# A change to a kernel

A Trainium2 kernel in raw Bass. Each change is traced through the code before it is run; then its result is given, and at the end why.

## The inputs

From the reference program:

~~~python
D_MODEL = 1024
BATCH = 1
SEQ = 512
DEPTH = 1
GRID_W = 64
CTX_LEN = 256
N_Q_HEADS = 8
N_KV_HEADS = 2
HEAD_DIM = 64
GROUP = N_Q_HEADS // N_KV_HEADS
ATTN_DIM = N_Q_HEADS * HEAD_DIM
KV_DIM = N_KV_HEADS * HEAD_DIM
CONV_DIM = D_MODEL - ATTN_DIM
MIX_DIM = ATTN_DIM + CONV_DIM
CONV_K = 3
OFF_K = ATTN_DIM
OFF_V = OFF_K + KV_DIM
OFF_B = OFF_V + KV_DIM
OFF_C = OFF_B + CONV_DIM
OFF_U = OFF_C + CONV_DIM
MIX_IN_DIM = OFF_U + CONV_DIM
D_FF = 2816
N_MOD = 9
ROPE_THETA = 10000.0
Q_BLOCK = 128
ATTN_SCALE = HEAD_DIM ** -0.5
EPS = 1e-6
D_MIX = D_MODEL
RET_HEADS = 4
RET_WIDTH = D_MIX // 2
RET_DK = RET_WIDTH // RET_HEADS
RET_DV = RET_WIDTH // RET_HEADS
GLA_HEADS = 4
GLA_WIDTH = D_MIX - RET_WIDTH
GLA_DV = GLA_WIDTH // GLA_HEADS
GLA_DK = GLA_DV // 2
GLA_RANK = 16
GLA_GATE_NORM = 16.0
CHUNK = 64
ROPE_BASE = 10000.0
N_KEYS = 128
N_EXPERTS = N_KEYS * N_KEYS
PEER_HEADS = 8
PEER_TOPK = 16
PEER_DQ = 256
PEER_BLOCK = 128
N_MOD_2 = 6
IN_COLS = sum(IN_SIZES)
def setup_inputs(seed=0):
    out = dict(first_inputs(seed))
    for name, value in second_inputs(seed + 1).items():
        if name != "x":
            out[name + "_2"] = value
    return out
def setup_inputs(seed=0):
    import zlib
    import numpy as np
    out = dict(_drawn_inputs(seed))
    spreads = {}
    factors = {'norm_ffn1': 4.836,
     'q_norm': 8.0,
     'k_norm': 8.0,
     'attn_out_norm': 3.888,
     'conv_out_norm': 3.896,
     'norm_ffn2': 5.283,
     'norm1_w_2': 5.11,
     'norm2_w_2': 4.561,
     'gla_gk_bias_f_2': 7.121,
     'gla_gk_bias_b_2': 7.716,
     'norm_f_w_2': 2.837}
    for name, (base, spread) in spreads.items():
        noise = np.random.default_rng([zlib.crc32(name.encode()), seed]).standard_normal(out[name].shape)
        drawn = base * np.exp(spread * noise) if base else spread * noise
        out[name] = __import__('jax').numpy.asarray(drawn.astype(out[name].dtype))
    for name, factor in factors.items():
        out[name] = (out[name] * factor).astype(out[name].dtype)
    return out
~~~

## The kernel

This version passes the check below. Parts that the changes do not touch are left out, as marked.

~~~python
from contextlib import ExitStack
import concourse.bass as bass
import numpy as np
from concourse import mybir
F32 = mybir.dt.float32
F32R = mybir.dt.float32r
U32 = mybir.dt.uint32
I32 = mybir.dt.int32
ALU = mybir.AluOpType
ACT = mybir.ActivationFunctionType
AX_X = mybir.AxisListType.X
ds = bass.ds
P = 128
# ... lines 14 to 17 left out
TC = T + C
HALF = TC // 2
# ... lines 20 to 22 left out
W_RING = 4
# ... lines 24 to 39 left out
RET_SCALE = 128 ** -0.5
# ... lines 41 to 45 left out
SLOTS = PEER_H * PEER_K
N_HEADS = 4 * PEER_H
N_PICKS = N_HEADS * PEER_K
BATCH = 4
SEARCH_PARTS = 14
CREDIT = 2
UNIT = {}
_at = 0
for _name, _n in (("tokens", 6), ("ffn1_in", 44), ("ffn1_out", 8), ("q", 4), ("k", 1), ("v", 1), ("gb", 4), ("vT", 1),
# ... lines 55 to 64 stand in the diff
                       ("ffn1_out", [UNIT["ffn1_out"] + q // 3 for q in range(OUT_TILES)]),
                       ("mix_in", [UNIT[n] + t for n, m in (("q", 4), ("k", 1), ("v", 1), ("gb", 4), ("gc", 4), ("u", 4)) for t in range(m)]),
                       ("mix_out", [UNIT["mix_out"] + t for t in range(KD)]),
                       ("ffn2_in", [UNIT["ffn2_in"] + f // 2 for f in range(2 * FT)]),
                       ("ffn2_out", [UNIT["ffn2_out"] + q // 3 for q in range(OUT_TILES)]),
                       ("proj", [UNIT[n] + t for n, m in (("rq", range(4)), ("rk", range(4)), ("rv", BY_FEATURE), ("rg", range(4)), ("gq", range(2)),
                                                          ("gk", range(2)), ("gv", BY_FEATURE), ("gg", range(4)), ("lr", range(1))) for t in m]),
                       ("w_out", [UNIT["w_out"] + t for t in range(KD)]),
                       ("peer_q", [UNIT["peer_q"] + t for t in range(2 * PEER_H)])):
    TILE_OF[_stage] = len(TILE_END)
    TILE_END += [u + 1 for u in _units]
N_TILES = len(TILE_END)
TILE_FREE = [0] * W_RING + TILE_END[:-W_RING]
CHUNK_USED, SHORT_TILES = {}, []
for _n, _stage in enumerate(("ffn1_out", "ffn2_out")):
    for _q in range(OUT_TILES):
        if _q % 3 == 2:
            SHORT_TILES.append(TILE_OF[_stage] + _q)
        else:
            CHUNK_USED[TILE_OF[_stage] + _q] = 2 * KD * _n + _q // 3 * 2 + _q % 3 + 1
ROWS = {}
_at = 0
for _name, _n in (("c", 8), ("c_ctx", 8), ("norm_ffn1", 8), ("norm_mix", 8), ("attn_out_norm", 4),
                  ("conv_out_norm", 4), ("norm_ffn2", 8), ("final_norm", 8), ("c_2", 8), ("c_ctx_2", 8),
                  ("norm1_w_2", 8), ("norm2_w_2", 8), ("norm_f_w_2", 8), ("conv_w", 12),
                  ("q_norm", 1), ("k_norm", 1), ("gla_gk_bias_f_2", 2), ("gla_gk_bias_b_2", 2)):
# ... lines 91 to 109 left out
def constants():
    t = np.zeros((P, N_CONST), np.float32)
    def put(name, value):
        at, n = CONST[name]
# ... lines 114 to 118 left out
    pairs, halves = np.zeros((P, P)), np.zeros((P, P))
    pairs[p[0::2] + 1, p[0::2]], pairs[p[0::2], p[0::2] + 1] = -1.0, 1.0
    halves[p[:64] + 64, p[:64]], halves[p[:64], p[:64] + 64] = -1.0, 1.0
    put("swap_pairs", pairs)
    put("swap_halves", halves)
# ... lines 124 to 163 left out
def build(nc, a, out):
    with ExitStack() as ctx:
# ... lines 166 to 174 left out
        acc = pb("acc", [P, 4, 512])
# ... lines 176 to 189 left out
        squares, squares_parts = sb_split("squares", 2 * TC)
# ... lines 191 to 195 left out
        gkup = sb("gkup", 2 * 256, parts=32)
# ... lines 197 to 201 left out
        def v_(name, j=0, n=1):
            at = ROWS[name][0] + j
            return vec[:, at:at + n]
# ... lines 205 to 218 left out
        sq = squares[:, :].rearrange("p (s t) -> p s t", s=2)
# ... lines 220 to 257 left out
        lr = modw[0:32, 2 * T:2 * T + TC]
        dist, cos_halves, sin_halves = hi(0, N_DIST), hi(1152, T), hi(1664, T)
        DX, DC = hi(3072, 2, N_DX), hi(4864, 2, N_DC)
        la = hi(6144, 2 * 2, TC).rearrange("p (d a) t -> p d a t", d=2)
        retP = hi(9216, 2, T)
# ... lines 263 to 294 left out
        w_loaded = [sem(f"w_loaded{i}") for i in range(W_RING)]
# ... lines 296 to 301 left out
        acc_ready = sem("acc_ready")
        acc_free = [sem(f"acc_free{i}") for i in range(2)]
        rows_zeroed, vec_turned, vec_ready, cond_ready = sem("rows_zeroed"), sem("vec_turned"), sem("vec_ready"), sem("cond_ready")
        sq_ready, sq_used, rstd_ready = sem("sq_ready"), sem("sq_used"), sem("rstd_ready")
# ... lines 306 to 315 left out
        decay_abs, decay_exp, la_ready, ln_ready = sem("decay_abs"), sem("decay_exp"), sem("la_ready"), sem("ln_ready")
# ... lines 317 to 340 left out
        def emptied(eng, u):
            eng.wait_ge(acc_free[u % 2], u // 2 + CREDIT)
        @block.tensor
        def _(pe):
# ... lines 345 to 347 left out
            def begin(u):
                pe.wait_ge(acc_free[u % 2], u // 2 + 1)
                return 2 * (u % 2)
            def product(o, w, x, k, last):
                return nc.tensor.matmul(o, w, x, start=(k == 0), stop=(k == last))
            def stat_tile(j, tiles, t, weights, only=None):
                pe.wait_ge(sq_ready, n.sq + 1)
# ... lines 355 to 362 left out
                mm.then_inc(sq_used, 1)
# ... lines 364 to 394 left out
            def to_features(u, src):
# ... lines 396 to 399 left out
                mm.then_inc(acc_ready, 1)
# ... lines 401 to 421 left out
            def ffn_in(name, width, halves, h_before, mods=False):
# ... lines 423 to 425 left out
                def step(i, blk):
                    for q in range(units):
                        sub, hf = q // halves, q % halves
                        u0 = base + q
                        b = 2 * (u0 % 2)
                        pe.wait_ge(acc_free[u0 % 2], i * halves + (u0 // 2 + 1))
# ... lines 432 to 440 left out
                        mm.then_inc(acc_ready, 1)
# ... lines 442 to 451 left out
            def ffn_out(name, width, high, low, ff_before, between):
                for j in range(KD):
                    b = begin(UNIT[name] + j)
                    for c, (first, stop) in enumerate(CHUNKS):
# ... lines 456 to 463 left out
                        mm.then_inc(chunk_used if c < 2 else acc_ready, 1)
# ... lines 465 to 473 left out
            def feature_tile(u, s, high, low, width=T, halves=1, cols=P, arriving=None, order=range(KD)):
# ... lines 475 to 482 left out
                mm.then_inc(acc_ready, 1)
            def to_tokens(u, features):
# ... lines 485 to 487 left out
                mm.then_inc(acc_ready, 1)
# ... lines 489 to 504 left out
            for t in range(5):
# ... lines 506 to 508 left out
                nc.tensor.matmul(acc[:, b, :], c_("swap_pairs"), qT[:, t, :] if t < 4 else kT[:, 0:T],
                                 start=True, stop=True).then_inc(acc_ready, 1)
            pe.wait_ge(copied, 5)
            for kv in range(KV_HEADS):
# ... lines 513 to 516 left out
                mm.then_inc(acc_ready, 1)
# ... lines 518 to 521 left out
            def scores(u):
# ... lines 523 to 527 left out
                for hf in range(2):
                    mm = nc.tensor.matmul(acc[:, b + hf, 0:HALF], qT[rows, h // 2, t * P:(t + 1) * P],
                                          kdup[rows, h // 4, hf * HALF:(hf + 1) * HALF], start=True, stop=True)
                mm.then_inc(acc_ready, 1)
# ... lines 532 to 558 left out
            for t in range(KD):
                feature_tile(UNIT["mix_out"] + t, TILE_OF["mix_out"] + t, mix_hir, mixTr,
# ... lines 561 to 576 left out
            s = TILE_OF["proj"]
            def both(name, s):
                for c in range(4 + 1):
                    if c < 4:
                        feature_tile(UNIT[name] + BY_FEATURE[c], s + c, hi768r, lo768r, HALF, 2)
                    if c >= 1:
                        emptied(pe, UNIT[name] + BY_FEATURE[c - 1])
                        to_tokens(UNIT[name] + BY_TOKEN[c - 1], sq[:, (c - 1) % 2, :])
            for t in range(4):
                feature_tile(UNIT["rq"] + t, s + t, hi768r, lo768r, arriving=(h_ready, 24) if t == 0 else None)
            for t in range(4):
                feature_tile(UNIT["rk"] + t, s + 4 + t, hi768r, lo768r, HALF, 2)
# ... lines 589 to 592 left out
                feature_tile(UNIT["gq"] + t, s + 16 + t, hi768r, lo768r)
            for t in range(2):
                feature_tile(UNIT["gk"] + t, s + 18 + t, hi768r, lo768r, HALF, 2)
            both("gv", s + 20)
            for t in range(4):
                feature_tile(UNIT["gg"] + t, s + 24 + t, hi768r, lo768r)
            feature_tile(UNIT["lr"], s + 28, hi768r, lo768r, HALF, 2, 32)
            for t in range(8):
                src = rq[:, t, :] if t < 4 else rk[:, t - 4, 0:T]
# ... lines 602 to 630 stand in the diff
                    ret_outputs(u - 1)
            for h in range(4):
                stat(1, T, c_("mean128"))
            banks = [mod_ps[:, :], misc[:, :], sums[:, 0, :], sums[:, 1, :]]
            pe.wait_ge(rstd_ready, n.job)
            pe.wait_ge(o_copied, 12)
            for d in range(2):
                base = UNIT[f"gla{d}"]
                for pr in range(2):
                    pe.wait_ge(gla_kd, 2 * d + pr + 1)
                    b = begin(base + pr)
# ... lines 642 to 644 left out
                    mm.then_inc(acc_ready, 1)
                emptied(pe, base)
                emptied(pe, base + 1)
                b = begin(base + 2)
# ... lines 649 to 654 left out
                mm.then_inc(acc_ready, 1)
                for pr in range(2):
                    b = begin(base + 3 + pr)
# ... lines 658 to 664 left out
                    mm.then_inc(acc_ready, 1)
                def gla_out(h):
                    emptied(pe, base + 5 + h)
# ... lines 668 to 677 left out
                for h in range(4):
                    b = begin(base + 5 + h)
# ... lines 680 to 682 left out
                    mm.then_inc(acc_ready, 1)
                    if h == 0:
                        pe.wait_ge(gla_states, 12 * (d + 1))
                        emptied(pe, base + 3)
                        emptied(pe, base + 4)
# ... lines 688 to 693 left out
            for t in range(KD):
                feature_tile(UNIT["w_out"] + t, TILE_OF["w_out"] + t, y_hir, yTr, arriving=(y_ready, 8) if t == 0 else None)
            stat(KD, T, c_("mean1024"))
            for t in range(2 * PEER_H):
                feature_tile(UNIT["peer_q"] + t, TILE_OF["peer_q"] + t, hi512r, lo512r, arriving=(h_ready, 32) if t == 0 else None)
            pe.wait_ge(keys_loaded, 32)
            for g in range(2):
                b = begin(UNIT["keys"] + g)
                for j in range(8):
                    mm = nc.tensor.transpose(acc[:, b + j // 4, (j % 4) * P:(j % 4 + 1) * P], knat[:, 8 * g + j, :], ident)
                mm.then_inc(acc_ready, 1)
            emptied(pe, UNIT["keys"])
            emptied(pe, UNIT["keys"] + 1)
            for u in range(8):
# ... lines 708 to 712 left out
                mm.then_inc(acc_ready, 1)
            for t in range(4):
# ... lines 715 to 719 left out
                mm.then_inc(acc_ready, 1)
            for t in range(4):
# ... lines 722 to 724 left out
                mm.then_inc(acc_ready, 1)
            pe.wait_ge(rowsrc_ready, 16)
            for w in range(2):
# ... lines 728 to 731 left out
                mm.then_inc(acc_ready, 1)
# ... lines 733 to 746 left out
        def _(act):
            n = Tally()
            def link(ins):
                n.step += 1
                ins.then_inc(act_step, 1)
                act.wait_ge(act_step, n.step)
            def run(o, i, func, **kw):
                return nc.scalar.activation(o, i, func, **kw)
            def unit(u):
                act.wait_ge(acc_ready, u + 1)
                return 2 * (u % 2)
            def wide(b, cols=1024):
                return acc[:, b:b + 2, :].rearrange("p a n -> p (a n)")[:, 0:cols]
            def halves(o):
                return o.rearrange("p (a t) -> p a t", a=2)
            def stat(tiles, t, source, used=0, meanwhile=(), only=None):
                for j in range(tiles):
                    x1 = source(j)
                    if n.sq >= 2:
                        act.wait_ge(sq_used, n.sq - 1 if only is None else n.sq)
                    run(sq[:, n.sq % 2 if only is None else only, 0:t], x1, ACT.Square).then_inc(sq_ready, 1)
# ... lines 768 to 770 left out
                act.wait_ge(sq_used, n.sq)
# ... lines 772 to 775 left out
                run(rstd[:, 0:t], logs[:, 0:t], ACT.Exp, scale=-0.5).then_inc(rstd_ready, 1)
# ... lines 777 to 784 left out
            def high_part(s, turn=0):
                act.wait_ge(w_loaded[s % W_RING], turn * 16 + (s // W_RING + 1) * 16)
                cols, blocks = 32 if s == TILE_OF["w_out"] - 1 else P, 6 if isinstance(turn, int) and s + turn * W_RING in SHORT_TILES else KD
                run(Whir[:, s % W_RING, 0:blocks, 0:cols], Wlo[:, s % W_RING, 0:blocks, 0:cols], ACT.Copy).then_inc(w_high, 1)
# ... lines 789 to 792 left out
            def high_of(dst, src, j):
                run(dst[:, j, :], src[:, j, :], ACT.Copy).then_inc(y_high, 1)
# ... lines 795 to 799 left out
            def silus(name, width, halves, mods=False):
                base, s0, units = UNIT[name], TILE_OF[name], 2 * halves
                def step(i, w=None):
                    for q in range(units):
                        u0 = base + q
                        act.wait_ge(acc_ready, i * units + (u0 + 1))
                        run(sg[:, u0 % 2, 0:width], acc[:, 2 * (u0 % 2), 0:width], ACT.Silu).then_inc(silu_ready, 1)
# ... lines 807 to 832 left out
            for name in ("q_norm", "k_norm"):
                for hf in range(2):
                    at = ROWS[name][0]
                    act.dma_start(rows1[at:at + 1, hf * 64:(hf + 1) * 64], a[name]).then_inc(vec_loaded, 16)
# ... lines 837 to 841 left out
            act.dma_start(gkup[0:16, 0:256], a["gla_gk_up_f_2"][0]).then_inc(vec_loaded, 16)
            act.dma_start(gkup[16:32, 256:512], a["gla_gk_up_b_2"][0]).then_inc(vec_loaded, 16)
            mod_load(a["w_ada"], FIRST_GROUPS, 0, None)
            for r in range(1, 6, 2):
                u = UNIT["tokens"] + r
                b = unit(u)
                run(x_[:, :, r * P:(r + 1) * P], wide(b).rearrange("p (j t) -> p j t", j=KD), ACT.Copy).then_inc(acc_free[u % 2], 1)
            act.wait_ge(vec_ready, 1)
            for blk, pair in enumerate((("c", "c_ctx"), ("c_2", "c_ctx_2"))):
                for w, name in enumerate(pair):
                    run(cnd[:, blk, :, w], v_(name, 0, KD), ACT.Silu).then_inc(cond_ready, 1)
# ... lines 853 to 856 left out
            run(dec[:, 16:24], dec[:, 8:16], ACT.Exp, scale=-1.0).then_inc(decay_exp, 1)
# ... lines 858 to 861 left out
            def ff_parts(name, first, ff, high):
                for f in range(FT):
                    for u in range(first + f * len(high[f]), first + (f + 1) * len(high[f])):
                        emptied(act, u)
                    if name == "ffn2_out" and f == 0 or name == "ffn1_out" and f == 2:
                        act.wait_ge(acc_ready, UNIT[name])
# ... lines 868 to 888 left out
            def take(name, t, o, func=ACT.Copy, cols=T):
# ... lines 890 to 892 left out
                run(o, src, func).then_inc(acc_free[u % 2], 1)
# ... lines 894 to 904 left out
            run(vtok, wide(b, 6 * P).rearrange("p (r n) -> p r n", r=6), ACT.Copy).then_inc(acc_free[u % 2], 1)
# ... lines 906 to 922 left out
            for step in range(32 + 4):
                if step < 32:
# ... lines 925 to 928 left out
                    b = unit(u)
                    run(halves(prob[:, step % 3, :]), acc[:, b:b + 2, 0:HALF], ACT.Exp, scale=HD ** -0.5,
                        bias=small[:, step % 2:step % 2 + 1], accum_out=small[:, 2 + step % 2:3 + step % 2]).then_inc(exp_ready, 1)
                if 3 <= step < 35:
# ... lines 933 to 936 left out
                    run(probT[:, (u // 4) % 2, 0:3, (u % 4) * P:(u % 4 + 1) * P],
                        sums[:, 0, 0:HALF].rearrange("p (r n) -> p r n", r=3), ACT.Copy).then_inc(probT_act, 1)
                if step >= 7 and (step - 7) % 4 == 0 or step == 35:
# ... lines 940 to 942 left out
                    run(mixT[rows, h // 2, :], misc[rows, :], ACT.Copy).then_inc(o_copied, 1)
# ... lines 944 to 953 left out
            def behind(name):
                s = TILE_OF[name]
                for j in range(KD - W_RING):
                    ahead(s + j)
                stat(KD, T, lambda j: updated(name, j, T), meanwhile=range(s + KD, s + KD + W_RING))
# ... lines 959 to 963 left out
            def renormed(j):
                act.wait_ge(x1_ready, j + 1)
                emptied(act, UNIT["tokens2"])
                emptied(act, UNIT["tokens2"] + 1)
                return x_[:, j, :]
            s0 = TILE_OF["proj"]
            stat(KD, TC, renormed, meanwhile=range(s0, s0 + W_RING))
            shift(3, hi768r, lo768, ADA_TILES, TC, 3)
            def both(name, s, dst):
                for c in range(4 + 1):
                    if c < 4:
                        ahead(s + c)
                    if c >= 1:
                        u = UNIT[name] + BY_TOKEN[c - 1]
                        b = unit(u)
                        run(dst[:, :, (c - 1) * P:c * P], wide(b, 6 * P).rearrange("p (r n) -> p r n", r=6),
# ... lines 980 to 983 left out
            for t in range(4):
                take("rk", t, halves(rk[:, t, :]), cols=TC)
# ... lines 986 to 989 left out
                ahead(s0 + 12 + t)
            for t in range(2):
                take("gq", t, gq[:, t, :])
                ahead(s0 + 16 + t)
            for t in range(2):
                take("gk", t, halves(gk[:, t, :]), cols=TC)
                ahead(s0 + 18 + t)
            both("gv", s0 + 20, gv)
            for t in range(4):
# ... lines 999 to 1015 stand in the diff
            for h in range(4):
                act.wait_ge(dist_arg, h + 1)
                if h:
                    act.wait_ge(dist_done, h)
                run(DX[:, h % 2, :], DX[:, h % 2, :], ACT.Exp)
# ... lines 1021 to 1026 stand in the diff
            for h in range(4):
                def head(j, h=h):
                    act.wait_ge(o_copied, 9 + h)
                    return rq[:, h, :]
                stat(1, T, head, 13 + h)
            for d in range(2):
                base = UNIT[f"gla{d}"]
                e = (gE if d == 0 else gkd)[:, :, 0:T]
                g = (gG if d == 0 else gE)[:, :, 0:T]
                act.wait_ge(gla_arg, 2 * d + 1)
                run(gla_decay,
                    gG[:, :, 0:T].rearrange("p a (c i) -> p a c i", i=CHUNK)[:, :, :, CHUNK - 1],
                    ACT.Exp, scale=1.0 / GATE_NORM)
                if d:
                    act.wait_ge(acc_ready, UNIT["gla0"] + 2)
                run(e, g, ACT.Exp, scale=1.0 / GATE_NORM).then_inc(gla_exp, 1)
                act.wait_ge(gla_qk, 6 * d + 4)
                run(e, g, ACT.Exp, scale=-1.0 / GATE_NORM).then_inc(gla_exp, 1)
                act.wait_ge(gla_arg, 2 * d + 2)
                run(gE, gE, ACT.Exp, scale=1.0 / GATE_NORM).then_inc(gla_exp, 1)
                for pr in range(2):
                    u = base + pr
                    b = unit(u)
                    run(gkd_tok[:, :, pr * P:(pr + 1) * P], wide(b, 6 * P).rearrange("p (r n) -> p r n", r=6),
                        ACT.Copy).then_inc(acc_free[u % 2], 1)
            banks = [mod_ps[:, :], misc[:, :], sums[:, 0, :], sums[:, 1, :]]
            for h in range(4):
                act.wait_ge(gla_o, 4 + h + 1)
                run(og[:, h, :], banks[h], ACT.Copy).then_inc(o_copied, 1)
# ... lines 1056 to 1067 left out
            behind("w_out")
            shift(4, hi512r, lo512, ADA_TILES + 3 * KD, T, 3)
            for t in range(16):
                if t % 2 == 0:
                    take("peer_q", t, pq[:, t, :])
                ahead(TILE_OF["peer_q"] + t)
            for u0 in range(8):
                u = UNIT["peer_s"] + u0
                b = unit(u)
                run(s_all[:, u0 // 2, 1024 * (u0 % 2):1024 * (u0 % 2) + 1024], wide(b), ACT.Copy).then_inc(acc_free[u % 2], 1)
            for name, dst in (("xb", xb), ("xtok", xtok)):
                for t in range(4):
                    u = UNIT[name] + t
                    b = unit(u)
                    run(dst[:, t, :], wide(b), ACT.Copy).then_inc(acc_free[u % 2], 1)
            for w, dst in enumerate((g2row, nfrow)):
                u = UNIT["rows"] + w
                b = unit(u)
                run(dst, wide(b), ACT.Copy).then_inc(acc_free[u % 2], 1)
            def softmax_exp(i):
                act.wait_ge(top_ready, i + 1)
                run(p_exp, p_top, ACT.Exp, bias=p_neg, accum_out=p_sum).then_inc(p_exp_ready, 1)
            def expert_weights(i, b):
# ... lines 1091 to 1093 left out
                run(p_act[:, part], p_dot[:, part], ACT.Gelu).then_inc(gelu_ready, 1)
                act.wait_ge(weights_ready, first // BATCH + 1)
                for n in range(first, first + BATCH):
                    if n >= N_DIAG:
                        act.wait_ge(up_used, n - N_DIAG + 1)
                    run(diag[n % N_DIAG], ident, ACT.Copy, scale=p_w[:, n % PEER_K:n % PEER_K + 1]).then_inc(diag_ready, 1)
            def final_std(t):
                act.wait_ge(ssq_ready, t + 1)
                run(p_std, p_ssq, ACT.Sqrt, scale=1.0 / D, bias=c_("eps")).then_inc(fstd_ready, 1)
# ... lines 1103 to 1114 left out
        def _(dve):
            n = Tally()
            V = nc.vector
            def link(ins):
                n.step += 1
                ins.then_inc(dve_step, 1)
                dve.wait_ge(dve_step, n.step)
            def unit(u):
                dve.wait_ge(acc_ready, u + 1)
                return 2 * (u % 2)
            def free(ins, u):
                ins.then_inc(acc_free[u % 2], 1)
            def wide(b, cols=1024):
                return acc[:, b:b + 2, :].rearrange("p a n -> p (a n)")[:, 0:cols]
            def halves(o):
                return o.rearrange("p (a t) -> p a t", a=2)
# ... lines 1131 to 1133 left out
            def scale(norm, high, low, part, t, tile):
                kinds = ((0, 0, T), (1, T, TC))[:1 if t == T else 2]
                for j in range(KD + 1):
                    if j < KD:
                        for c, lo, up_to in kinds:
                            ins = V.scalar_tensor_tensor(low[:, j, lo:up_to], x_[:, j, lo:up_to], gain[:, norm, j, c:c + 1], rstd[:, lo:up_to],
                                                         ALU.mult, ALU.mult)
                        ins.then_inc(h_scaled, 1)
                    if j >= 1:
                        dve.wait_ge(h_high, 8 * norm + j)
                        for c, lo, up_to in kinds:
                            ins = V.scalar_tensor_tensor(part[:, j - 1, lo:up_to], low[:, j - 1, lo:up_to],
                                                         mod[:, tile + j - 1, c:c + 1], high[:, j - 1, lo:up_to], ALU.add, ALU.subtract)
                        ins.then_inc(h_ready, 1)
            def low_of(part, y, high, j, count):
                dve.wait_ge(y_high, count)
                V.tensor_tensor(part[:, j, :], y[:, j, :], high[:, j, :], ALU.subtract).then_inc(y_ready, 1)
            def modulation(stage, first, last, gain_of, half_of):
# ... lines 1152 to 1155 left out
                for norm, name, tile in gain_of:
                    ins = V.scalar_tensor_tensor(gain[:, norm], mod[:, tile:tile + KD, :], 1.0,
# ... lines 1158 to 1165 left out
            def swiglu(name, width, sides, done, mods=False):
                units, base = 2 * sides, UNIT[name]
                def step(i):
                    for q in range(units):
                        u0 = base + q
                        sub, hf = q // sides, q % sides
# ... lines 1172 to 1179 left out
            def ff_parts(ff, high, low, before):
                for f in range(FT):
                    dve.wait_ge(ff_high, before + f + 1)
                    width = ff.shape[2] // len(high[f])
                    for hf, part in enumerate(high[f]):
                        at = slice(hf * width, (hf + 1) * width)
                        ins = V.tensor_tensor(low[:, f, at], ff[:, f, at], part, ALU.subtract)
                    ins.then_inc(ff_ready, 1)
            def residual(name, sides, ffn, mods=False):
                for j in range(KD):
# ... lines 1190 to 1192 left out
                    for kind, lo, hi_, bank, at in parts:
                        x1 = x_[:, j, lo:hi_]
                        ins = V.scalar_tensor_tensor(x1, acc[:, b + bank, at:at + hi_ - lo], hgate[:, ffn, j, kind:kind + 1], x1,
# ... lines 1196 to 1199 left out
            V.memset(gkup[:, :], 0.0).then_inc(rows_zeroed, 1)
# ... lines 1201 to 1253 left out
            def rope(u, dst, cos, sin, before):
# ... lines 1255 to 1259 left out
                V.tensor_tensor(dst, dst, tmp[:, 0:T], ALU.add).then_inc(copied, 1)
# ... lines 1261 to 1263 left out
            for t in range(4):
                y = mixT[:, 4 + t, :]
                emptied(dve, UNIT["gb"] + t)
                link(V.tensor_scalar(y, cu[:, t, 0:T], v_("conv_w", t), None, ALU.mult))
                for tap in (1, 2):
                    link(V.scalar_tensor_tensor(y, cu[:, t, tap:tap + T], v_("conv_w", tap * 4 + t), y, ALU.mult, ALU.add))
                V.tensor_tensor(y, y, gb[:, t, :], ALU.mult).then_inc(conv_ready, 1)
            def branch_norm(first, name):
                stat()
                for t in range(4):
                    y = mixT[:, first + t, :]
                    V.scalar_tensor_tensor(y, y, v_(name, t), rstd[:, 0:T], ALU.mult, ALU.mult).then_inc(normed, 1)
            branch_norm(4, "conv_out_norm")
            for step in range(32 + 3):
                if 1 <= step < 33:
# ... lines 1279 to 1281 left out
                    free(V.reciprocal(inv, small[:, 2 + u % 2:3 + u % 2]), UNIT["scores"] + u)
                    emptied(dve, UNIT["scores"] + u)
                    V.tensor_scalar(prob[:, u % 3, :], prob[:, u % 3, :], inv, None, ALU.mult).then_inc(prob_ready, 1)
                if step < 32:
                    b = unit(UNIT["scores"] + step)
                    top = small[:, 8 + step % 2:9 + step % 2]
                    link(V.tensor_reduce(top, acc[:, b:b + 2, 0:HALF], mybir.AxisListType.XY, ALU.max))
                    V.tensor_scalar(small[:, step % 2:step % 2 + 1], top, -HD ** -0.5, None, ALU.mult).then_inc(negmax_ready, 1)
                if step >= 3:
# ... lines 1291 to 1294 left out
                    V.tensor_copy(probT[:, (u // 4) % 2, 3:6, (u % 4) * P:(u % 4 + 1) * P],
                                  sums[:, 1, 0:HALF].rearrange("p (r n) -> p r n", r=3)).then_inc(probT_dve, 1)
# ... lines 1297 to 1301 left out
            def gated_residual(name, gate_tile):
                for j in range(KD):
                    u = UNIT[name] + j
                    b = unit(u)
                    free(V.scalar_tensor_tensor(x_[:, j, 0:T], acc[:, b, :], mod[:, gate_tile + j, 0:1], x_[:, j, 0:T],
                                                ALU.mult, ALU.add), u)
            gated_residual("mix_out", 5 * KD)
            stat()
            scale(2, hi512r, lo512, lo512r, T, 6 * KD)
# ... lines 1311 to 1315 left out
            for r in range(2):
                u = UNIT["tokens2"] + r
                b = unit(u)
                free(V.tensor_copy(x_[:, :, T + r * P:T + (r + 1) * P], wide(b).rearrange("p (j t) -> p j t", j=KD)), u)
            stat()
            for j in range(KD):
                V.scalar_tensor_tensor(x_[:, j, 0:T], x_[:, j, 0:T], v_("final_norm", j), rstd[:, 0:T],
                                       ALU.mult, ALU.mult).then_inc(x1_ready, 1)
            stat()
            scale(3, hi768r, lo768, lo768r, TC, ADA_TILES)
            def take(name, t, o, src):
                u = UNIT[name] + t
                b = unit(u)
                free(V.tensor_copy(o, src(b)), u)
            for name in ("rv", "gv"):
                for c in range(4):
                    take(name, BY_FEATURE[c], halves(sq[:, c % 2, :]), lambda b: acc[:, b:b + 2, 0:HALF])
            take("lr", 0, halves(lr), lambda b: acc[0:32, b:b + 2, 0:HALF])
# ... lines 1334 to 1348 stand in the diff
                V.scalar_tensor_tensor(x1, dist[:, 0:N_DX], dec[:, 8 + h:9 + h], x1,
                                       ALU.mult, ALU.min).then_inc(dist_arg, 1)
            dve.wait_ge(dist_loaded, 16)
            distances(0)
            distances(1)
            for h in range(4):
                dve.wait_ge(dist_exp, h + 1)
                V.tensor_tensor(DX[:, h % 2, 384:384 + P], DX[:, h % 2, 384:384 + P], ident, ALU.add)
                V.tensor_tensor(DC[:, h % 2, :], DC[:, h % 2, :], sq[:, 1, 0:N_DC], ALU.add).then_inc(dist_done, 1)
# ... lines 1358 to 1371 stand in the diff
                V.tensor_tensor(gate, gate, o, ALU.mult).then_inc(normed, 1)
            for h in range(4):
                head_norm(rq[:, h, :], yT[:, h, :])
            def chunks(x1):
                return x1.rearrange("p (c i) -> p c i", i=CHUNK)
            dve.wait_ge(o_ready, 8 + 24)
            for d in range(2):
                base = UNIT[f"gla{d}"]
                for pr in range(2):
                    ins = V.tensor_tensor_scan(gG[:, pr, :], c_("chunk_reset"), la[:, d, pr, :], 0.0, ALU.mult, ALU.add)
# ... lines 1382 to 1384 left out
                else:
                    link(ins)
                    for pr in range(2):
                        G4 = chunks(gG[:, pr, 0:T])
                        ins = V.tensor_tensor(chunks(gE[:, pr, 0:T]), G4[:, :, CHUNK - 1:CHUNK].to_broadcast([P, NCH, CHUNK]), G4, ALU.subtract)
                    link(ins)
                    for pr in range(2):
                        ins = V.tensor_tensor(gE[:, pr, 0:T], gE[:, pr, 0:T], la[:, d, pr, 0:T], ALU.add)
# ... lines 1393 to 1403 left out
                for pr in range(2):
                    if d == 0:
                        G4 = chunks(gG[:, pr, 0:T])
                        V.tensor_tensor(chunks(gE[:, pr, 0:T]), G4[:, :, CHUNK - 1:CHUNK].to_broadcast([P, NCH, CHUNK]), G4, ALU.subtract)
                        ins = V.tensor_tensor(gE[:, pr, T:TC], gG[:, pr, TC - 1:TC].to_broadcast([P, C]), gG[:, pr, T:TC], ALU.subtract)
                    else:
                        ins = V.tensor_tensor(gE[:, pr, :], gG[:, pr, :], la[:, d, pr, :], ALU.subtract)
# ... lines 1411 to 1414 left out
                link(V.memset(gP[:, :, :], 0.0))
                u = base + 2
                b = unit(u)
                order = list(range(NCH)) if d == 0 else list(range(NCH - 1, -1, -1))
                free(V.tensor_copy(gS[:, :, order[0], :], acc[:, b, 0:2 * P].rearrange("p (a v) -> p a v", a=2)), u)
                emptied(dve, u)
                for pr in range(2):
                    u = base + 3 + pr
                    b = unit(u)
                    for i in range(NCH - 1):
                        c = order[i]
                        ins = V.scalar_tensor_tensor(gS[:, pr, order[i + 1], :], gS[:, pr, c, :], gla_decay[:, pr, c:c + 1],
                                                     acc[:, b + c % 2, (c // 2) * P:(c // 2 + 1) * P], ALU.mult, ALU.add)
# ... lines 1428 to 1430 left out
                        else:
                            free(ins, u)
                mask = c_(("causal_f", "causal_b")[d]).bitcast(I32).unsqueeze(1).to_broadcast([P, 4, P])
                for h in range(4):
                    u = base + 5 + h
                    b = unit(u)
                    if h >= 2:
                        dve.wait_ge(gla_o, 4 * d + h - 1)
                    free(V.copy_predicated(gP[:, h % 2, :].rearrange("p (r n) -> p r n", r=4), mask,
# ... lines 1440 to 1482 left out
            def candidates(i):
# ... lines 1484 to 1486 left out
                V.tensor_tensor(cand.rearrange("p (a b) -> p a b", a=16), key_top[:, 0:16].unsqueeze(2).to_broadcast([P, 16, 16]),
                                key_top[:, 16:32].unsqueeze(1).to_broadcast([P, 16, 16]), ALU.add).then_inc(topk_step, 1)
# ... lines 1489 to 1516 left out
            def picked_keys(i):
                tops(i, 11)
                for m in range(2):
                    half = pick[:, 16 * m:16 * m + 16, :]
                    ins = V.tensor_tensor(half, half, key_no[:, 16 * m:16 * m + 16].unsqueeze(1).to_broadcast([P, 16, 16]), ALU.mult)
                ins.then_inc(topk_step, 1)
            def key_numbers(i):
                tops(i, 12)
                V.tensor_reduce(chosen, pick, AX_X, ALU.add).then_inc(topk_step, 1)
            def expert_numbers(i):
                tops(i, 13)
                V.scalar_tensor_tensor(idx_all[:, i * PEER_K:(i + 1) * PEER_K], chosen[:, 0:16], float(N_KEYS), chosen[:, 16:32],
                                       ALU.mult, ALU.add).then_inc(idx_ready, 1)
# ... lines 1530 to 1639 left out
        def _(pool):
            def low_part(s):
                pool.wait_ge(w_high, s + 1)
                p, cols, blocks = s % W_RING, 32 if s == TILE_OF["w_out"] - 1 else P, 6 if s in SHORT_TILES else KD
                nc.gpsimd.tensor_tensor(Wlor[:, p, 0:blocks, 0:cols], Wlo[:, p, 0:blocks, 0:cols], Whir[:, p, 0:blocks, 0:cols],
                                        ALU.subtract).then_inc(w_ready, 1)
# ... lines 1646 to 1655 left out
            for n in range(N_PICKS):
                if n == 4:
                    pool.wait_ge(acc_ready, UNIT["peer_s"] + 8)
                if n == PAIRS_BEFORE_ROWS:
                    pool.wait_ge(acc_ready, UNIT["rows"] + 2)
                gather(n)
        @block.sync
        def _(sp):
# ... lines 1664 to 1666 left out
            def tile_load(s, w, tile, cols=P, free=None):
                if free is None and s - W_RING in CHUNK_USED:
                    sp.wait_ge(chunk_used, CHUNK_USED[s - W_RING])
                else:
                    if free is None:
                        free = TILE_FREE[s]
                    if not isinstance(free, int) or free > 0:
                        sp.wait_ge(acc_ready, free)
                src = w[ds(tile, 1), :, :].rearrange("t p (k n) -> (t p) k n", n=P)
                sp.dma_start(Wlo[:, s % W_RING, :, 0:cols], src[:, :, 0:cols]).then_inc(w_loaded[s % W_RING], 16)
# ... lines 1677 to 1679 left out
            def ffn_in(name, w, halves):
                s0 = TILE_OF[name]
                def step(i):
                    for f in range(2):
                        for m in range(2):
                            s = s0 + 2 * f + m
                            free = TILE_FREE[s] if isinstance(i, int) else i * 2 * halves + (UNIT[name] + (f - 1) * halves)
# ... lines 1687 to 1690 left out
            def ffn_out(name, w):
                for q in range(OUT_TILES):
                    s, (first, stop) = TILE_OF[name] + q, CHUNKS[q % 3]
                    if s - W_RING in CHUNK_USED:
                        sp.wait_ge(chunk_used, CHUNK_USED[s - W_RING])
                    else:
                        sp.wait_ge(acc_ready, TILE_FREE[s])
                    src = w[q // 3, :, first * P:stop * P].rearrange("p (f n) -> p f n", n=P)
                    sp.dma_start(Wlo[:, s % W_RING, 0:stop - first, :], src).then_inc(w_loaded[s % W_RING], 16)
# ... lines 1700 to 1714 left out
            sp.wait_ge(acc_ready, UNIT["rope_q"])
            sp.dma_start(hid[:, 0:2 * T], a["rope"][:, 0:2 * T]).then_inc(pairs_loaded, 16)
            stage_load("mix_out", a["w_mix_out"])
            sp.wait_ge(acc_ready, UNIT["ffn2_in"])
# ... lines 1719 to 1723 left out
            sp.wait_ge(acc_ready, UNIT["rope_r"])
# ... lines 1725 to 1727 left out
            sp.wait_ge(acc_ready, UNIT["w_out"] + 1)
# ... lines 1729 to 1751 left out
~~~

## The check

Each version is built for the chip and then run in the instruction-level simulator with its race detector on. The run must end, and the outputs must be finite and agree with the reference within bounds. A version can fail by a data race, a semaphore race, a deadlock, NaN or inf, wrong values, a read of memory that it has not written, or a refusal by the build. The simulator fills memory that was never written with NaN and refuses most reads of bytes that still belong to an earlier tile.

## Change 1, to the kernel above

~~~diff
--- before.py
+++ after.py
@@ -55,10 +55,11 @@
                   ("gc", 4), ("u", 4), ("rope_q", 4), ("rope_k", 1), ("kdup", 2), ("scores", 32),
                   ("mix_out", 8), ("ffn2_in", 22), ("ffn2_out", 8), ("tokens2", 2), ("rq", 4), ("rk", 4),
                   ("rv", 8), ("rg", 4), ("gq", 2), ("gk", 2), ("gv", 8), ("gg", 4), ("lr", 1),
-                  ("rope_r", 8), ("decay", 4), ("ret", 24), ("gla0", 9), ("gla1", 9), ("w_out", 8),
+                  ("rope_r", 8), ("ret", 12), ("decay", 4), ("ret_b", 12), ("gla0", 9), ("gla1", 9), ("w_out", 8),
                   ("peer_q", 16), ("keys", 2), ("peer_s", 8), ("xb", 4), ("xtok", 4), ("rows", 2)):
     UNIT[_name] = _at
     _at += _n
+RET_UNIT = [UNIT["ret"] + u for u in range(12)] + [UNIT["ret_b"] + u for u in range(12)]
 BY_FEATURE, BY_TOKEN = (0, 1, 3, 5), (2, 4, 6, 7)
 TILE_OF, TILE_END = {}, []
 for _stage, _units in (("ffn1_in", [UNIT["ffn1_in"] + f // 2 * 2 + 1 for f in range(2 * FT)]),
@@ -602,29 +603,32 @@
                 emptied(pe, UNIT["rq"] + t)
                 b = begin(UNIT["rope_r"] + t)
                 nc.tensor.matmul(acc[:, b, :], c_("swap_halves"), src, start=True, stop=True).then_inc(acc_ready, 1)
-            emptied(pe, UNIT["lr"])
-            for u in range(4):
-                b = begin(UNIT["decay"] + u)
-                at = (u // 2) * 256 + (u % 2) * P
-                for hf in range(2):
-                    mm = nc.tensor.matmul(acc[:, b + hf, 0:HALF], gkup[:, at:at + P], lr[:, hf * HALF:(hf + 1) * HALF],
-                                          start=True, stop=True)
-                mm.then_inc(acc_ready, 1)
+            def decay_logits():
+                emptied(pe, UNIT["lr"])
+                for u in range(4):
+                    b = begin(UNIT["decay"] + u)
+                    at = (u // 2) * 256 + (u % 2) * P
+                    for hf in range(2):
+                        mm = nc.tensor.matmul(acc[:, b + hf, 0:HALF], gkup[:, at:at + P], lr[:, hf * HALF:(hf + 1) * HALF],
+                                              start=True, stop=True)
+                    mm.then_inc(acc_ready, 1)
             pe.wait_ge(copied, 5 + 8)
             outs = [misc, mod_ps]
             def ret_scores(u):
                 h, r = u // 6, u % 6
-                b = begin(UNIT["ret"] + u)
+                b = begin(RET_UNIT[u])
                 nc.tensor.matmul(acc[:, b, :], rk[:, h, r * P:(r + 1) * P], rq[:, h, :],
                                  start=True, stop=True).then_inc(acc_ready, 1)
             def ret_outputs(u):
                 h, r = u // 6, u % 6
-                emptied(pe, UNIT["ret"] + u)
+                emptied(pe, RET_UNIT[u])
                 if r == 0 and h >= 2:
                     pe.wait_ge(o_copied, 8 + h - 1)
                 mm = product(outs[h % 2][:, :], rv[:, r, h * P:(h + 1) * P], retP[:, u % 2, :], r, 5)
                 mm.then_inc(o_ready, 1)
             for u in range(25):
+                if u == 12:
+                    decay_logits()
                 if u < 24:
                     ret_scores(u)
                 if u >= 1:
@@ -999,17 +1003,16 @@
                 take("gg", t, yT[:, 4 + t, :], ACT.Silu)
                 if t == 0:
                     ahead(s0 + 24)
-            soft = sq[:, 0, :]
-            act.wait_ge(sq_used, n.sq)
-            for u in range(4):
-                emptied(act, UNIT["decay"] + u)
-                if u:
-                    act.wait_ge(la_ready, u)
-                link(run(soft, la[:, u // 2, u % 2, :], ACT.Abs))
-                link(run(soft, soft, ACT.Exp, scale=-1.0))
-                run(soft, soft, ACT.Ln, bias=1.0).then_inc(ln_ready, 1)
-            for s in range(TILE_OF["w_out"], TILE_OF["w_out"] + W_RING):
-                high_part(s)
+            def decay_logs():
+                soft = sq[:, 0, :]
+                act.wait_ge(sq_used, n.sq)
+                for u in range(4):
+                    emptied(act, UNIT["decay"] + u)
+                    if u:
+                        act.wait_ge(la_ready, u)
+                    link(run(soft, la[:, u // 2, u % 2, :], ACT.Abs))
+                    link(run(soft, soft, ACT.Exp, scale=-1.0))
+                    run(soft, soft, ACT.Ln, bias=1.0).then_inc(ln_ready, 1)
             def ret_out(h):
                 act.wait_ge(o_ready, 8 + 6 * (h + 1))
                 run(rq[:, h, :], [misc, mod_ps][h % 2][:, :], ACT.Copy).then_inc(o_copied, 1)
@@ -1021,6 +1024,11 @@
                 run(DC[:, h % 2, :], dist[:, T:], ACT.Exp, scale=dec[:, 8 + h:9 + h])
                 run(sq[:, 1, 0:N_DC], dist[:, T:], ACT.Exp, scale=dec[:, 16 + h:17 + h],
                     bias=dec[:, 20 + h:21 + h]).then_inc(dist_exp, 1)
+                if h == 1:
+                    for s in range(TILE_OF["w_out"], TILE_OF["w_out"] + W_RING):
+                        high_part(s)
+                if h == 3:
+                    decay_logs()
                 if h:
                     ret_out(h - 1)
             ret_out(3)
@@ -1334,15 +1342,17 @@
             dve.wait_ge(halves_loaded, 16)
             for t in range(8):
                 rope(UNIT["rope_r"] + t, rq[:, t, :] if t < 4 else rk[:, t - 4, 0:T], cos_halves, sin_halves, 5 + t)
-            soft = sq[:, 0, :]
-            for u in range(4):
-                b = unit(UNIT["decay"] + u)
-                free(V.tensor_scalar(halves(la[:, u // 2, u % 2, :]), acc[:, b:b + 2, 0:HALF],
-                                     v_(("gla_gk_bias_f_2", "gla_gk_bias_b_2")[u // 2], u % 2), None, ALU.add), UNIT["decay"] + u)
-            for u in range(4):
-                dve.wait_ge(ln_ready, u + 1)
-                z = la[:, u // 2, u % 2, :]
-                V.scalar_tensor_tensor(z, z, 0.0, soft, ALU.min, ALU.subtract).then_inc(la_ready, 1)
+            def decay_logits():
+                for u in range(4):
+                    b = unit(UNIT["decay"] + u)
+                    free(V.tensor_scalar(halves(la[:, u // 2, u % 2, :]), acc[:, b:b + 2, 0:HALF],
+                                         v_(("gla_gk_bias_f_2", "gla_gk_bias_b_2")[u // 2], u % 2), None, ALU.add), UNIT["decay"] + u)
+            def decay_logs():
+                soft = sq[:, 0, :]
+                for u in range(4):
+                    dve.wait_ge(ln_ready, u + 1)
+                    z = la[:, u // 2, u % 2, :]
+                    V.scalar_tensor_tensor(z, z, 0.0, soft, ALU.min, ALU.subtract).then_inc(la_ready, 1)
             def distances(h):
                 x1 = DX[:, h % 2, :]
                 link(V.tensor_scalar(x1, dist[:, 0:N_DX], dec[:, 16 + h:17 + h], None, ALU.mult))
@@ -1358,14 +1368,17 @@
                 dve.wait_ge(dist_done, h + 1)
                 for r in range(6):
                     u = 6 * h + r
-                    b = unit(UNIT["ret"] + u)
+                    b = unit(RET_UNIT[u])
                     if u >= 2:
                         dve.wait_ge(o_ready, 8 + u - 1)
                     decay = DX[:, h % 2, 384 - P * r:384 - P * r + T] if r < 4 else DC[:, h % 2, P - P * (r - 4):P - P * (r - 4) + T]
-                    free(V.scalar_tensor_tensor(retP[:, u % 2, :], acc[:, b, :], RET_SCALE, decay, ALU.mult, ALU.mult), UNIT["ret"] + u)
+                    free(V.scalar_tensor_tensor(retP[:, u % 2, :], acc[:, b, :], RET_SCALE, decay, ALU.mult, ALU.mult), RET_UNIT[u])
                 if h + 2 < 4:
-                    emptied(dve, UNIT["ret"] + 6 * h + 5)
+                    emptied(dve, RET_UNIT[6 * h + 5])
                     distances(h + 2)
+                if h == 1:
+                    decay_logits()
+            decay_logs()
             def head_norm(o, gate):
                 stat()
                 link(V.tensor_tensor(o, o, rstd[:, 0:T], ALU.mult))
~~~

### Trace

1. The diff, hunk by hunk.
   - Unit table: `decay` (4) moves between `ret` (12) and a new `ret_b` (12). `RET_UNIT` maps the 24 retention units. Touches `acc` banks, `acc_ready`, `acc_free`.
   - PE: the decay matmuls become `decay_logits()`, called at `u == 12`. Reads `gkup`, `lr`.
   - ACT: the Abs/Exp/Ln chain becomes `decay_logs()`, called at `h == 3` before `ret_out(2)`. It uses `sq[:, 0, :]`, `la`, `la_ready`, `ln_ready`. The four `w_out` `high_part` calls move to `h == 1`.
   - DVE: split into `decay_logits()` (end of `h == 1`) and `decay_logs()` (after the head loop, before `head_norm`).
   - DVE retention loop: indices become `RET_UNIT`.

2. Does PE still raise `acc_ready` in unit order? At u=0..11 PE issues `ret_scores(0..11)`. At u=12 it issues four decay units, then `ret_scores(12)`, which is `ret_b`+0. At u=23 it issues `ret_b`+11, and at u=24 only `ret_outputs(23)`. This matches the table: 12, 4, 12. The total is still 28, so `gla0` keeps its number and bank parity.

3. Do the frees match? DVE frees ret 0..5 at h=0, 6..11 at h=1, then decay 0..3, then ret_b 0..11. That is also unit order, and every one is freed by DVE, so each `acc_free` counter rises in sequence. `emptied(act, UNIT["decay"] + u)` asks for `u // 2 + CREDIT`, a count reached only once that unit has been freed. No false early pass.

4. Can PE and DVE block each other at the middle? Decay 0 and 1 need ret 10 and 11 freed. DVE unit 11 waits `o_ready >= 8 + 10`, which counts outputs 0..9; output 9 is issued at u=10 and output 10 at u=11, before `decay_logits`. So both are freed. Decay 2 needs decay 0 freed by DVE, which first does `distances(3)` after `emptied(dve, RET_UNIT[11])`, all reachable. Then ret_b 0 needs decay 2 freed, which DVE does next. This closes.

5. Can ACT's `decay_logs()` at h=3 block the third or fourth head? Its u=1 waits `la_ready >= 1`, raised by DVE after its whole head loop. DVE at h=3 needs `dist_exp` 4, raised just before the call. PE's output 18 (h=3, r=0) needs `o_copied >= 8 + 3 - 1 = 10`. ACT has done `ret_out(0)` and `ret_out(1)` by then, giving 10. DVE's unit 23 needs `o_ready >= 8 + 22`, which follows. `ret_out(2)` is not needed by any of these. No cycle.

6. ACT at h=2: `ret_out(1)` waits `o_ready >= 8 + 12`, so output 11, issued at u=12 after the decay matmuls. Those need only PE and DVE. Closed.

7. Are `lr` and `la` valid at the later time? `lr` is written by `take("lr", ...)` on DVE, and PE still has `emptied(pe, UNIT["lr"])`. `la` is at `hi(6144, ...)` through 9216, `retP` begins at 9216, `DC` begins at 4864 and two rows of 640 end at 6144. No overlap with what the retention loop writes there. Other views of `modw` are left out, so nothing is claimed of them.

8. Is `DX` now written sooner over projection operands? `distances(0)` follows rope units on DVE, and those wait for `acc_ready` past the `lr` unit, hence past the last projection matmul. Closed.

9. ACT writes `sq[:, 1, 0:N_DC]` at h=0 before the `sq_used` wait that now sits in `decay_logs`. Earlier readers of that slot include the norm statistics and the `gv` transposes. `stat` itself ends on `act.wait_ge(sq_used, n.sq)`, and ACT's `both("gv", ...)` waited for the last transposed unit. Ordered. `soft` is row 0 and the exponentials use row 1, so they do not collide.

10. `high_part` at h=1 waits only for `w_loaded`; the load itself waits for `TILE_FREE` through `acc_ready`, and the projection is over. Closed.

11. Who protects `soft` after its last use? DVE's last trip is `dve.wait_ge(ln_ready, 4)` and then `V.scalar_tensor_tensor(z, z, 0.0, soft, ALU.min, ALU.subtract).then_inc(la_ready, 1)`, reading 768 columns of `sq[:, 0, :]`. Its increment makes `la_ready` 4. ACT waits `la_ready` only for u=1, 2, 3, so at most 3. In the old order, DVE issued `distances(0)` after that read, and ACT waited for `dist_arg` before going on; that ordered the read before any later ACT write of row 0. In the new order all four `dist_arg` waits lie before `decay_logs()`.

12. What does ACT do next? `ret_out(2)` waits `o_ready >= 8 + 18` and `ret_out(3)` waits `o_ready >= 8 + 24`. These come from PE outputs that depend on DVE's `retP` writes, all issued before DVE's `decay_logs`. So neither says anything about the soft read. Then `stat(1, T, head, 13 + h)` runs: `head` waits `o_copied`, which ACT itself raises; `sq_used` comes from PE's earlier statistics. Then `run(sq[:, n.sq % 2 ...], x1, ACT.Square)`.

13. Does the parity of `n.sq` save it? One tile per head alternates rows, so row 0 is written at head 0 or head 1. If at head 1, does anything of head 0 wait on DVE after the soft read? Head 0's statistic needs PE's matmul on `sq`, ordered by `sq_ready`, not DVE. A wait using `used` = 13 for h=0 cannot require head 0's own `normed`, since that needs head 0's `rstd`. The wait for 14 belongs to head 1; the visible order puts Square ahead of the closing `sq_used` wait, and the lines that use `used` are left out. On either parity no printed line orders the Square after the last soft read.

14. Other DVE consequences: the scan reads `la` after `decay_logs` and four `head_norm` calls with linked steps and a statistic wait between. Closed.

15. Forecast: the schedule has no cycle and counters agree. The fault ranked first is the unordered pair of ACT's Square into `sq[:, 0, 0:T]` and DVE's u=3 read of `soft`, in SBUF. The two `ret_out` copies give the read time to finish in practice, so values may well be right, but nothing printed orders the accesses; a race detector should report it.

Verdict before the run: it fails with a data race (chance of passing: 12 in 100).

### Result

The version failed with a data race.

~~~text
RaceCondition: Single-core race (core 0)
WRITE(squares) without proper synchronization with prior op READ(squares) which is DVE instruction #659, but this WRITE is only synchronized with DVE instructions through #658.
Prior Instruction I-12721 : DVE TensorScalarPtr wait:S[ln_ready]>=4 out=[dt.float32@hid_set+8448:[[12288, 128], [1, 768]]] in=[dt.float32@hid_set+8448:[[12288, 128], [1, 768]], 0, dt.float32@squares_set:[[1536, 128], [1, 768]]] op0=AluOpType.min reverse0=False op1=AluOpType.subtract reverse1=False apply_transpose=False is_tensor_scalar_addr=False is_scalar_tensor_tensor=True is_tensor_tensor_scan=False negate_second_output=False  update:S[la_ready]++1
Current Instruction I-9842 : ACT Activation wait:S[sq_used]>=53 out=[dt.float32@squares_set:[[1536, 128], [1, 512]]] in=[dt.float32@arena_set+4608:[[17148, 128], [1, 512]], 0, 1, 0] func=ActivationFunctionType.Square  update:S[sq_ready]++1
~~~

## Trying a fix

Steps 11 to 13 found it: the READ is DVE #659, the `soft` subtraction with `ln_ready` >= 4, and the WRITE is ACT's Square behind `sq_used` >= 53. ACT needs `la_ready` at 4; waiting after `ret_out(3)` covers either `n.sq` parity.

~~~diff
--- before.py
+++ after.py
@@ -1033,4 +1033,5 @@
                     ret_out(h - 1)
             ret_out(3)
+            act.wait_ge(la_ready, 4)
             for h in range(4):
                 def head(j, h=h):
~~~

The fourth `la_ready` increment comes from DVE #659 itself, so every later Square follows the read. DVE reaches it after its head loop and `ln_ready` 4, which ACT has already supplied; neither needs anything ACT issues after `ret_out(3)`, so no cycle arises. The remaining risk is a second race that this report hid, among views of `modw` or `squares` on left-out lines; it looks small. Chance of passing: 88 in 100.

The patched version passed the check.

The passing run confirms that the one added wait removes the reported race, that nothing deadlocks, and that the detector found no second race; the patched version was not run on a chip. The patch cures the fault with a real order and keeps the whole change. It gives up only the overlap of ACT's next work with DVE's last subtraction. The wait could also stand in `head`, beside its `o_copied` wait.

## Why change 1 failed

The deciding rule comes from the message and the Trainium skill's big-picture page: engines run in parallel and synchronize only through semaphores, so a count that covers all but the last read leaves that read unordered. In the passing kernel the subtractions came before `distances(0)`, and ACT's `dist_arg` waits protected them. A chip is exposed too: a late DVE read would take squares for logarithms. Whether the timing there ever lets it happen was not run.

The trace in hindsight. Steps 11 to 13 decided it, and they hold. The addresses agree with step 7: `la` starts at 6144, and its fourth block at 6144 + 3 × 768 = 8448 is the message's offset.

Step 13 left the parity open and rested on left-out lines for `used`. The message settles the row: the write starts at offset 0 of `squares`, and the awaited count of 53 gives `n.sq` = 54, an even count. The patched version ran to its end without a deadlock, in line with steps 4 to 6.

To carry over. When a block that reads a shared scratch buffer moves later on its engine, find the wait on the other engine that used to cover the block's last read, and check that the next writer of the scratch still waits for something ordered after that read: the read's own final count, or an increment that follows it, as `dist_arg` did here.
